# A change to a kernel

A Trainium2 kernel in raw Bass. Each change is traced through the code before it is run; then its result is given, and at the end why.

## The inputs

From the reference program:

~~~python
D_MODEL = 1024
BATCH = 1
SEQ = 256
DEPTH = 2
HEAD_DIM = 64
MIX_WIDTH = D_MODEL
DIFF_WIDTH = MIX_WIDTH // 2
MOBA_WIDTH = MIX_WIDTH - DIFF_WIDTH
DIFF_HEADS = DIFF_WIDTH // (2 * HEAD_DIM)
DIFF_V_DIM = 2 * HEAD_DIM
MOBA_HEADS = MOBA_WIDTH // HEAD_DIM
PROJ_WIDTH = 3 * DIFF_WIDTH + 3 * MOBA_WIDTH
N_BIAS_HEADS = DIFF_HEADS + MOBA_HEADS
D_FF = ((8 * D_MODEL // 3 + 127) // 128) * 128
CONV_WIDTH = 3
DIFF_Q_BLOCK = 128
MOBA_BLOCK = 256
MOBA_TOPK = 3
MOBA_Q_CHUNK = 64
REL_BUCKETS = 32
REL_MAX_EXACT = REL_BUCKETS // 2
REL_MAX_DISTANCE = 1024
NORM_EPS = 1e-6
GRID_W = 64
CTX_LEN = 256
MIX_WIDTH_2 = D_MODEL
A_HEADS = MIX_WIDTH_2 // (2 * HEAD_DIM)
A_WIDTH = A_HEADS * HEAD_DIM
DECAY_LORA = 64
ICLR_LORA = 64
GATE_LORA = 128
B_HEADS = MIX_WIDTH_2 // (2 * HEAD_DIM)
B_KV_HEADS = 2
WINDOW = 128
BLOCK = 128
C_HEADS = MIX_WIDTH_2 // (2 * HEAD_DIM)
NA_KH = 8
NA_KW = 16
NA_QC = 16
NA_KC = 32
D_HEADS = MIX_WIDTH_2 // (2 * HEAD_DIM)
D_KV_HEADS = 2
def setup_inputs(seed=0):
    out = dict(first_inputs(seed))
    for name, value in second_inputs(seed + 1).items():
        if name != "x":
            out[name + "_2"] = value
    return out
def setup_inputs(seed=0):
    import zlib
    import numpy as np
    out = dict(_drawn_inputs(seed))
    spreads = {}
    factors = {'ln_attn_g': 3.881,
     'qk_norm_g': 5.699,
     'diff_subln_g': 6.801,
     'ln_ffn_g': 4.736,
     'conv_b': 4.69,
     'g_post_mix_2': 13.652,
     'g_pre_ff_2': 11.17,
     'g_post_ff_2': 16.459,
     'a_w2_2': 22.273,
     'a_a0_2': 6.065,
     'a_gn_w_2': 24.531,
     'a_gn_b_2': 56.944,
     'b_sink_2': 45.798,
     'c_rpb_2': 10.391,
     'd_q_gain_2': 8.0,
     'd_k_gain_2': 8.0,
     'a_k_k_2': 2.757,
     'a_r_k_2': 4.145}
    for name, (base, spread) in spreads.items():
        noise = np.random.default_rng([zlib.crc32(name.encode()), seed]).standard_normal(out[name].shape)
        drawn = base * np.exp(spread * noise) if base else spread * noise
        out[name] = __import__('jax').numpy.asarray(drawn.astype(out[name].dtype))
    for name, factor in factors.items():
        out[name] = (out[name] * factor).astype(out[name].dtype)
    return out
~~~

## The kernel

This version passes the check below. Parts that the changes do not touch are left out, as marked.

~~~python
import math
from contextlib import ExitStack
import numpy as np
import concourse.bass as bass
from concourse import mybir
F32 = mybir.dt.float32
U8 = mybir.dt.uint8
R32 = mybir.dt.float32r
ALU = mybir.AluOpType
ACT = mybir.ActivationFunctionType
AX_X = mybir.AxisListType.X
P = 128
D = 1024
KT = D // P
SEQ = 256
TT = SEQ // P
DEPTH = 2
# ... lines 18 to 107 left out
def first_and_second_block(nc, I, consts, out):
    with ExitStack() as ctx:
        def sb(name, shape, dt=F32):
            return ctx.enter_context(nc.sbuf_tensor(name, shape, dt))
        made = {}
        def sem(name):
            if name not in made:
                made[name] = ctx.enter_context(nc.semaphore(name))
            return made[name]
# ... lines 117 to 130 left out
        arena = sb("arena", [P, n_arena + (HIGH + RAW) * SLOT])
# ... lines 132 to 144 left out
        ident, head_ones, flip64, ones = const("ident"), const("head_ones"), const("flip64"), const("ones")
# ... lines 146 to 154 left out
            def take(self, *shape):
                n = int(np.prod(shape))
                v = arena[:, self.at:self.at + n]
                self.at += n
                assert self.at <= self.end, self.at
                if len(shape) == 2:
                    v = v.rearrange("p (a b) -> p a b", a=shape[0])
                elif len(shape) == 3:
                    v = v.rearrange("p (a b c) -> p a b c", a=shape[0], b=shape[1])
                elif len(shape) == 4:
                    v = v.rearrange("p (a b c d) -> p a b c d", a=shape[0], b=shape[1], c=shape[2])
                return v
# ... lines 167 to 178 left out
        acc_at, tr_at, sc_at, val_at, grp_at = {}, {}, {}, {}, {}
        fills = [0, 0, 0, 0, 0]
        def stage(key, acc=0, tr=0, sc=0, val=0, grp=0):
            acc_at[key], tr_at[key], sc_at[key], val_at[key], grp_at[key] = fills
            for i, n in enumerate((acc, tr, sc, val, grp)):
                fills[i] += n
        acc_full, tr_full, sc_full = sem("acc_full"), sem("tr_full"), sem("sc_full")
# ... lines 186 to 189 left out
        POOLS = {"acc": (banks, acc_full, acc_drained), "tr": (trs, tr_full, tr_drained), "sc": (scs, sc_full, sc_drained),
# ... lines 191 to 193 left out
        def claim(pe, pool, f):
            b, _, drained = POOLS[pool]
            if f >= len(b):
                pe.wait_ge(drained[f % len(b)], f // len(b))
            return b[f % len(b)]
        def filled(eng, pool, f):
            b, full, _ = POOLS[pool]
            eng.wait_ge(full, f + 1)
            return b[f % len(b)]
        def drain(pool, f):
            _, _, drained = POOLS[pool]
            return drained[f % len(drained)]
        def wait_drained(eng, pool, f):
            _, _, drained = POOLS[pool]
            eng.wait_ge(drained[f % len(drained)], f // len(drained) + 1)
# ... lines 209 to 214 left out
        def r32(v):
            row = arena.shape[1]
            p0, at = v.offset // row, v.offset % row
            last = at + sum(step * (n - 1) for step, n in list(v.ap)[1:])
            i = max(n for n, a in enumerate(edges) if a <= at)
            assert last < edges[i + 1], (at, last)
            width = edges[i + 1] - edges[i]
            return bass.AP(tensor=windows[i][:, :].tensor, offset=p0 * width + at - edges[i], ap=[[width, v.ap[0][1]]] + list(v.ap)[1:])
# ... lines 223 to 287 left out
        def ahead_act(act, g):
            g = min(g, chunk_at["out2_0"] - 1) if held[0] else g
            while splits["high"] < len(split_chunks) and split_chunks[splits["high"]] <= g:
# ... lines 291 to 295 left out
                act.activation(r32(high_slot(c)[:, 0:size(c)]), raw_slot(c)[:, 0:size(c)], ACT.Copy).then_inc(high_made, 1)
                splits["high"] += 1
        def ahead_dve(dve, g):
            g = min(g, chunk_at["out2_0"] - 1) if held[1] else g
            while splits["low"] < len(split_chunks) and split_chunks[splits["low"]] <= g:
# ... lines 301 to 304 left out
                dve.tensor_tensor(r32(w), w, r32(high_slot(c)[:, 0:size(c)]), ALU.subtract).then_inc(split_made, 1)
# ... lines 306 to 316 left out
        LAT = [0, 1]
        ALL = [0, 1, 2, 3]
        LATS = [2, 3]
# ... lines 320 to 328 left out
        for l in range(DEPTH):
# ... lines 330 to 345 left out
            plan_tok(("out1", l), I["w_out"][l], KT, acc_at[("out1", l)], [LAT] * 2)
# ... lines 347 to 353 left out
            plan_tok(("down1", l), I["w_down"][l], FT, acc_at[("down1", l)], [LAT] * 2)
# ... lines 355 to 365 left out
            stage(("prep", j), sc=2, tr=2)
        stage("kT", tr=4)
        stage("qT", tr=4)
        stage("attBl", acc=16, tr=16 + 4, sc=8 + 4)
# ... lines 370 to 376 stand in the diff
            stage(("step", s), acc=12, tr=4, sc=4 * (LEVELS - 1))
            if s == NCH - 2:
                stage(("rwkv_turned", 0), tr=2)
            if s >= NCH - 2:
# ... lines 381 to 507 left out
        def norm_quarter(norm, tt, half):
            key, src, ready, gain, shift, dst = norm
            hi, lo = (v[:, 4 * half:4 * half + 4, tt * P:(tt + 1) * P] for v in dst)
            cols = [(4 * half + k, slice(k * P, (k + 1) * P)) for k in range(4)]
            return norm_fill(key, tt, half), hi, lo, cols
        def norm_high(act, norm, tt):
            key, src, ready, gain, shift, dst = norm
            if shift:
                f, hi, lo, cols = norm_quarter(norm, tt, 1)
# ... lines 517 to 520 left out
            for half in range(2):
                f, hi, lo, cols = norm_quarter(norm, tt, half)
# ... lines 523 to 530 left out
        def norm_shifted(dve, norm, tt):
            key, src, ready, gain, shift, dst = norm
            f, hi, lo, cols = norm_quarter(norm, tt, 0)
# ... lines 534 to 537 left out
        def norm_low(dve, norm, tt, half, shifted=False):
            key, src, ready, gain, shift, dst = norm
            f, hi, lo, cols = norm_quarter(norm, tt, half)
# ... lines 541 to 543 left out
            if shift:
                wait_drained(dve, *f)
                dve.tensor_tensor(r32(lo), lo, r32(hi), ALU.subtract).then_inc(mod_norm_done, 1)
# ... lines 547 to 623 left out
        def feat_gemm(pe, key, f, n, rhs, start=0):
            for i in range(start, n):
# ... lines 626 to 628 left out
                for kt in range(KT):
                    x = rhs(kt)
                    ins = mm3(pe, ps[:, 0:x[0].shape[1]], both(w, lambda v: v[:, kt, (i % 2) * P:(i % 2 + 1) * P]), x,
                              kt == 0, kt == KT - 1)
                ins.then_inc(acc_full, 1)
        att_max, att_comb, att_sunk = sem("att_max"), sem("att_comb"), sem("att_sunk")
# ... lines 635 to 641 stand in the diff
                self.prob, self.probT, self.bias, self.sink, self.neg_lam, self.diff = prob, probT, bias, sink, neg_lam, diff
# ... lines 643 to 655 stand in the diff
                self.neg_max, self.total, self.recip = (stats(2 * n) for _ in range(3))
                self.extra = stats(2 * n) if sink else None
                self.mix = stats(n) if neg_lam is not None else None
                self.tr, self.ada_tr, self.more = [], [], []
                f = tr_at[key]
                for u in range(n + 1):
                    if self.ada and u % 2 == 0 and u >= 2:
                        self.ada_tr.append(f)
                        f += 1
                    if u < n:
# ... lines 666 to 668 left out
                        if u < extra:
# ... lines 670 to 675 left out
            def values_at(self, u):
                return ("val", val_at[self.key] + u) if self.group is not None else ("sc", self.sc[u])
# ... lines 678 to 683 left out
            def turn(self, pe, u):
# ... lines 685 to 690 left out
                for i, f in enumerate(self.tr[u]):
# ... lines 692 to 694 left out
                    ins.then_inc(tr_full, 1)
            def values(self, pe, u):
# ... lines 697 to 708 left out
                ins.then_inc(POOLS[self.values_at(u)[0]][1], 1)
            def values_by_feature(self, pe, u, ps):
# ... lines 711 to 719 left out
                ins.then_inc(POOLS[self.values_at(u)[0]][1], 1)
# ... lines 721 to 780 left out
            def scaled_by_act(self, u):
                return self.group is not None and u < self.n - 2
            def outputs_act(self, act, u):
                f = self.values_at(u)
                ps, y = filled(act, *f), self.y(u)
                for m in range(1 if self.diff(u) else 2):
                    c = slice(0, P) if self.diff(u) else slice(m * HD, (m + 1) * HD)
                    ins = act.activation(y[:, c], ps[:, c], ACT.Copy, scale=self.recip[:, 2 * u + m:2 * u + m + 1])
                ins.then_inc(drain(*f), 1)
            def outputs(self, dve, u):
                f = self.values_at(u)
# ... lines 792 to 794 left out
                else:
                    ins = dve.tensor_tensor(self.y(u).rearrange("p (m e) -> p m e", m=2),
                                            ps[:, 0:P].rearrange("p (m e) -> p m e", m=2),
                                            self.recip[:, 2 * u:2 * u + 2].unsqueeze(2).broadcast_to([P, 2, HD]), ALU.mult)
# ... lines 799 to 817 stand in the diff
                    if u < self.n:
# ... lines 819 to 837 stand in the diff
            def exps(self, act, u):
                w = self.width(u)
                act.wait_ge(att_max, self.base + u + 1)
                if u >= 2:
                    act.wait_ge(tr_full, self.tr[u - 2][-1] + 1)
# ... lines 843 to 846 left out
                if self.sink:
                    for m in range(2):
                        h = self.sink(u) + m
                        act.activation(self.extra[:, 2 * u + m:2 * u + m + 1], bcast[:, 2 + h:3 + h], ACT.Exp,
                                       bias=self.neg_max[:, 2 * u + m:2 * u + m + 1]).then_inc(att_sunk, 1)
            def keep_turned(self, act, u):
                if u >= 2:
                    filled(act, *self.values_at(u - 2))
                n = len(self.blocks(u))
                for i, f in enumerate(self.tr[u]):
                    c0, c1 = 512 * i, min(512 * i + 512, P * n)
# ... lines 858 to 872 stand in the diff
                        self.keep_turned(act, u - 1)
                    if self.ada and u % 2 == 1:
                        ada_act(act, self, u // 2)
                    if self.group is not None and u == self.n - 1:
# ... lines 877 to 884 stand in the diff
        x_landed = [sem(f"x_landed{tt}") for tt in range(TT)]
        rows_landed, t5_stored, t5_landed = sem("rows_landed"), sem("t5_stored"), sem("t5_landed")
        silu_cleared = sem("silu_cleared")
        half_set, lam_prod, lam_exp, bcast_row, bcast_set, t5_vec_ready = (
# ... lines 889 to 892 left out
        def param_dmas(eng, groups, landed, part=slice(None)):
            eng.wait_ge(params_cleared, 2 if groups[-1] else 1)
            for g in groups:
                for i, (name, n) in list(enumerate(PARAM_GROUPS[g]))[part]:
                    r = sum(rows for _, rows in PARAM_GROUPS[g][:i])
                    src = I[name]
                    letters = "abcd"[:len(src.shape)]
                    flat = src.rearrange(" ".join(letters) + " -> (" + " ".join(letters) + ")") if len(letters) > 1 else src
                    if name in HALF_ROWS:
                        eng.dma_start(prow[r:r + n, g, :].rearrange("n (two c) -> n two c", two=2),
                                      flat.rearrange("(n c) -> n c", c=HD).unsqueeze(1).broadcast_to([n, 2, HD])).then_inc(landed, 16)
# ... lines 904 to 931 left out
        def setup_pe(pe):
            pe.wait_ge(ident_landed, 16)
            pe.wait_ge(params_landed, 16 * len(PARAM_GROUPS[0]))
            pe.transpose(claim(pe, "tr", tr_at["params"])[:, 0:P], prow[:, 0, :], ident).then_inc(tr_full, 1)
        LATER_FILLS = [range(1, 4), range(4, len(PARAM_GROUPS))]
        def later_params_pe(pe):
            pe.wait_ge(later_params_landed, 16 * sum(len(group) for group in PARAM_GROUPS[1:]))
            for i, groups in enumerate(LATER_FILLS):
# ... lines 940 to 942 left out
                ins.then_inc(tr_full, 1)
# ... lines 944 to 959 left out
            dve.tensor_copy(pcol[:, 0, :], filled(dve, "tr", f)[:, 0:P]).then_inc(drain("tr", f), 1)
# ... lines 961 to 963 left out
                dve.tensor_copy(pcol[:, groups[0]:groups[-1] + 1, :], filled(dve, "tr", f)[:, 0:n * P].rearrange("p (a b) -> p a b", a=n))\
# ... lines 965 to 984 left out
            dve.tensor_scalar(neg_sink[:, :], bcast[:, 2:10], -1.0, None, ALU.mult).then_inc(drain("sc", sc_at["bcast"]), 1)
            f = sc_at["t5"]
            dve.tensor_copy(t5_vec[0:N_BIAS, :], filled(dve, "sc", f)[0:N_BIAS, 0:384]).then_inc(drain("sc", f), 1)
# ... lines 988 to 1018 left out
        def ada_act(act, att, i):
            f = att.ada_fill(i)
            ps = filled(act, "sc", f)
            act.activation(mod_row[:, :], ps[:, :], ACT.Copy).then_inc(drain("sc", f), 1)
        def ada_turn(pe, att, i):
            wait_drained(pe, "sc", att.ada_fill(i))
# ... lines 1025 to 1027 left out
            ins.then_inc(tr_full, 1)
        def ada_dve(dve, att, i):
            l, c = att.ada[i] // N_ADA, att.ada[i] % N_ADA
            ps = filled(dve, "tr", att.ada_tr[i])
            dve.tensor_tensor(mod[:, l, 4 * c:4 * c + 4, :], ps[:, 0:8].rearrange("p (a b) -> p a b", a=4),
                              col("b_ada_2", 6 * KT * l + 4 * c, 4).unsqueeze(2).broadcast_to([P, 4, 2]), ALU.add)\
               .then_inc(drain("tr", att.ada_tr[i]), 1)
# ... lines 1035 to 1060 left out
        def group_act(act, g, row):
            f = grp_at[("group", g)]
            act.activation(row, filled(act, "grp", f)[:, :], ACT.Copy).then_inc(drain("grp", f), 1)
        def group_turn(pe, g, row):
# ... lines 1065 to 1068 left out
            ins.then_inc(tr_full, 1)
# ... lines 1070 to 1090 left out
        def qkv_pe(pe, l):
            norm = ("attn", l)
            g = chunk_at[("qkv", l)]
            for cb in range(6):
# ... lines 1095 to 1117 left out
                if cb in PREV:
                    for tt in range(TT):
# ... lines 1120 to 1125 left out
                        ins.then_inc(tr_full, 1)
# ... lines 1127 to 1130 left out
        def qkv_act(act, l):
            g = chunk_at[("qkv", l)]
            for cb in range(6):
                ahead_act(act, g + 2 * cb + HIGH)
                for tt in range(TT):
                    f = acc_at[("qkv", l)] + 2 * cb + tt
                    ps = filled(act, "acc", f)
                    if cb not in QK:
                        act.activation(vv[:, cb // 3, tt, :], ps[:, :], ACT.Copy).then_inc(drain("acc", f), 1)
# ... lines 1140 to 1154 left out
        def qkv_dve(dve, l):
            g = chunk_at[("qkv", l)]
            for cb in range(6):
                ahead_dve(dve, g + 2 * cb + HIGH)
                if cb in QK:
# ... lines 1160 to 1165 left out
                    for tt in range(TT):
# ... lines 1167 to 1170 left out
                        if u >= 2:
                            dve.wait_ge(tr_full, tr_at[("qkv", l)] + u - 1)
                        dve.tensor_tensor(qn[:, tt, :].rearrange("p (h e) -> p h e", e=HD),
                                          bank("acc", f)[:, :].rearrange("p (h e) -> p h e", e=HD),
                                          qk_rs[:, c:c + 8].unsqueeze(2).broadcast_to([P, 8, HD]), ALU.mult).then_inc(drain("acc", f), 1)
# ... lines 1176 to 1202 left out
        def subnorm_act(act, l, att):
            def hook(u):
                if 9 <= u <= 12:
                    for n in (2 * (u - 9), 2 * (u - 9) + 1):
                        wait_drained(act, *att.values_at(n))
# ... lines 1208 to 1210 left out
        def subnorm_dve(dve, l, att):
            def hook(u):
# ... lines 1213 to 1215 left out
                if u == 15:
                    dve.wait_ge(sub_rstd, l + 1)
                    for n in (6, 7):
                        wait_drained(dve, *att.values_at(n))
                    rs = sub_rs[:, :].rearrange("p (h t) -> p t h", t=TT)
                    for qt in range(TT):
                        y = y1[:, qt, 0:512].rearrange("p (h e) -> p h e", e=P)
                        dve.tensor_tensor(y, y, rs[:, qt, :].unsqueeze(2).broadcast_to([P, 4, P]), ALU.mult).then_inc(sub_scaled, 1)
# ... lines 1224 to 1227 left out
        def yT1_pe(pe, l, att):
            pe.wait_ge(sub_scaled, TT * (l + 1))
            for f in (att.n - 2, att.n - 1):
                wait_drained(pe, *att.values_at(f))
            for g in range(4):
# ... lines 1233 to 1238 left out
                ins.then_inc(tr_full, 1)
        def yT1_gain(l, g):
            return (sub_gain[:, l:l + 1] if g < 2 else 1.0)
        def yT1_act(act, l):
            act.wait_ge(sub_gain_set, 1)
            for g in range(4):
                ps = filled(act, "tr", tr_at[("yT1", l)] + g)
                dst = yT1[0][:, 2 * g:2 * g + 2, :].rearrange("p a b -> p (a b)")
                act.activation(r32(dst), ps[:, :], ACT.Identity, scale=yT1_gain(l, g)).then_inc(yT1_high, 1)
        def yT1_dve(dve, l):
            dve.wait_ge(sub_gain_set, 1)
            for g in range(4):
                f = tr_at[("yT1", l)] + g
                ps = filled(dve, "tr", f)
                hi, lo = (v[:, 2 * g:2 * g + 2, :].rearrange("p a b -> p (a b)") for v in yT1)
                dve.wait_ge(yT1_high, 4 * l + g + 1)
                dve.scalar_tensor_tensor(r32(lo), ps[:, :], yT1_gain(l, g), r32(hi), ALU.mult, ALU.subtract).then_inc(drain("tr", f), 1)
# ... lines 1256 to 1260 left out
        def add_dve(dve, key, kts, after=None):
# ... lines 1262 to 1297 left out
        def up1_act(act, l):
            for i in range(FT + 2):
# ... lines 1300 to 1312 left out
                if i >= 2:
                    act.wait_ge(g_full, n - 1)
                    act.activation(r32(gT[0][:, i - 2, :]), gT[1][:, i - 2, :], ACT.Copy).then_inc(g_high, 1)
# ... lines 1316 to 1332 left out
        def up1_pool(pool, l):
            for i in range(FT + 2):
# ... lines 1335 to 1338 left out
                if i >= 2:
                    pool.wait_ge(g_high, n - 1)
                    lo = gT[1][:, i - 2, :]
                    pool.tensor_tensor(r32(lo), lo, r32(gT[0][:, i - 2, :]), ALU.subtract).then_inc(g_done, 1)
        def down1_pe(pe, l):
# ... lines 1344 to 1346 left out
            tok_gemm(pe, ("down1", l), acc_at[("down1", l)], FT, [LAT] * 2,
# ... lines 1348 to 1350 left out
        r2 = Region(at1)
        uT = r2.take(KT, S2), r2.take(KT, S2)
        yT = uT
        at2 = r2.at
        pA = r2.take(AT, S2)
        lc1 = r2.take(4, S2)
        at_gap = r2.at
        v_tok = r2.take(4, P)
        r2.take(512)
        at_turned = r2.at
        k_tok = r2.take(4, 256)
        rope_t = r2.take(2, 512)
        rate0 = r2.take(4, S2)
        gate_cols = r2.take(P)
        r0 = Region(0)
        rate1 = r0.take(4, S2)
# ... lines 1367 to 1371 left out
        yB, qT = yT[0][:, 0:4, :], yT[0][:, 4:8, :]
        probBT = yT[1][:, 4:8, :].rearrange("p (a b) c -> p a (b c)", a=2)
        kT = yT[1][:, 0:2, :]
        half_way = at2 - 6 * 512 - at_lora
        probB = arena[:, at_lora:at_lora + 2 * half_way].rearrange("p (a r) -> p a r", a=2)[:, :, 0:2 * 512].rearrange("p a (m c) -> p a m c", m=2)
        def q_tok(tt):
            return q_lat[:, tt - TT, :] if tt >= TT else yB[:, tt, :]
# ... lines 1379 to 1487 left out
        def projB_pe(pe):
# ... lines 1489 to 1499 left out
            def among(block, k0, n):
                if k0 == 0:
# ... lines 1502 to 1505 left out
                    for i in range(2):
                        for d in range(2):
                            s = slice(d * 64, d * 64 + 64)
                            ps = claim(pe, "tr" if i else "sc", lora_fill(i, n, d))
                            pe.matmul(ps[:, :], lora[s, i, n * P:(n + 1) * P], pA[s, 12 + i, :], start=True, stop=True)\
                              .then_inc(tr_full if i else sc_full, 1)
                else:
# ... lines 1513 to 1518 left out
                    ins.then_inc(tr_full, 1)
# ... lines 1520 to 1522 left out
            for n, tt in enumerate(QUERIES):
# ... lines 1524 to 1529 left out
                ins.then_inc(tr_full, 1)
        def dup_heads(ps, n=2):
            return ps.rearrange("p (k e) -> p k e", k=2).unsqueeze(2).broadcast_to([P, 2, n, HD])
        def projB_act(act):
            def keys(block):
                for tt in ALL:
# ... lines 1536 to 1538 left out
                    act.activation(v_tok[:, tt, :], ps[:, P:2 * P], ACT.Copy).then_inc(drain("acc", f), 1)
            def queries(block):
                for n, tt in enumerate(QUERIES):
                    f = acc_at["projB"] + 4 + n
                    act.activation(q_tok(tt), filled(act, "acc", f)[:, :], ACT.Copy).then_inc(drain("acc", f), 1)
# ... lines 1544 to 1551 left out
            for tt in ALL:
                f = tr_at["kT"] + tt
                act.activation(kT[:, :, tt * P:(tt + 1) * P], filled(act, "tr", f)[:, 0:2 * P].rearrange("p (a b) -> p a b", a=2),
                               ACT.Copy).then_inc(drain("tr", f), 1)
            tok_walk(act, ahead_act, "projB_q", KT, 1, queries)
            for n, tt in enumerate(QUERIES):
                f = tr_at["qT"] + n
                act.activation(qT[:, :, tt * P:(tt + 1) * P], filled(act, "tr", f)[:, :].rearrange("p (a b) -> p a b", a=4),
                               ACT.Copy, scale=SCALE).then_inc(drain("tr", f), 1)
# ... lines 1561 to 1563 left out
            dve.tensor_scalar(kk_ss[:, :], filled(dve, "sc", f)[:, 0:32], 1e-24, None, ALU.max).then_inc(drain("sc", f), 1)
# ... lines 1565 to 1584 left out
            for n in range(TT):
                wait_drained(pe, "tr", tr_at["qT"] + n)
        def behind_zeros(zeros, bias):
            return bass.AP(tensor=zeros.tensor, offset=zeros.offset, ap=[list(zeros.ap[0]), [bias.offset - zeros.offset, 2], [1, SEQ]])
        def heads(x, u, m, cols):
# ... lines 1590 to 1632 stand in the diff
        by_chunk = lambda v: v.rearrange("p (j c) -> p j c", j=4)
        ORDER = [list(range(NCH)), [3, 2, 1, 0, 7, 6, 5, 4]]
        def kk_act(act):
            wait_drained(act, "acc", acc_at["projA"] + 7)
            for j in range(4):
# ... lines 1638 to 1644 left out
        def decays_dve(dve, d):
# ... lines 1646 to 1648 left out
            link(dve, dve.tensor_tensor(chunked, chunked, l_mid[d].unsqueeze(2).broadcast_to([P, 4 * NCH, CH]), ALU.subtract))
# ... lines 1650 to 1662 left out
        def under_latent_dve(dve):
            def hook(u):
# ... lines 1665 to 1668 left out
                if u == 8:
                    dve.wait_ge(kk_rn, 1)
                    dve.tensor_copy(kk_wide.rearrange("p j (b e) -> p (j b) e", e=HD), kk_rs[:, :].unsqueeze(2).broadcast_to([P, 32, HD]))                       .then_inc(kk_widened, 1)
            return hook
        def under_context_pe(pe, att):
            def hook(u):
# ... lines 1675 to 1688 left out
                ins.then_inc(tr_full, 1)
            return hook
        def under_context_act(act, att):
            def hook(u):
                i = u - 5
                if i >= 0:
# ... lines 1695 to 1697 left out
                    act.activation(v_turned[:, 2 * i:2 * i + 2, :, :].rearrange("p c j v -> p (c j v)"), filled(act, "tr", f)[:, :],
                                   ACT.Copy).then_inc(drain("tr", f), 1)
            return hook
        def under_context_dve(dve, att):
            def hook(u):
                j = u - 1
                if 0 <= j < 4:
# ... lines 1705 to 1707 left out
                    dve.tensor_tensor(kk[:, j, :], kk[:, j, :], ps[:, :], ALU.mult).then_inc(drain("tr", att.more[j]), 1)
            return hook
        def prep_pool(pool, att):
            pool.wait_ge(prep_done, 8)
            for d in range(2):
                for j in range(4):
                    wait_drained(pool, "tr", att.more[3 if d else j])
# ... lines 1715 to 1766 left out
        def step_bk(pool, d, s):
            q, sl = scans[d], chunk_cols(d, s)
            if s:
                pool.wait_ge(tr_full, turned_fill(s - 1, d, 1) + 1)
# ... lines 1771 to 1776 left out
        def step_identity(pool, d, s):
# ... lines 1778 to 1780 left out
            pool.tensor_copy(q.xt[:, :, :], eye64.unsqueeze(1).broadcast_to([P, 4, CH])).then_inc(xt_reset[d], 1)
# ... lines 1782 to 1797 left out
        def step_pe(pe, s):
            out4 = lambda ps, j: ps[:, j * CH:(j + 1) * CH]
            first_step = s == 0
# ... lines 1801 to 1808 left out
            def turn(d, i):
                x = (scans[d].bh, scans[d].kh)[i]
                blocks(claim(pe, "tr", turned_fill(s, d, i)), CH, lambda j: x[:, j, :], lambda j: eye64).then_inc(tr_full, 1)
            for d, q in enumerate(scans):
                pe.wait_ge(bk_done[d], 2 * s + 2)
                pe.wait_ge(ar_done[d], s + 1)
                for g in range(2):
                    ps = claim(pe, "acc", nq_fill(s, d, g))
                    for i in range(2):
                        for b, x in enumerate((q.bh, q.kh)):
# ... lines 1819 to 1826 stand in the diff
            for d, i in TURNS[:2]:
                turn(d, i)
            for lev in range(1, LEVELS):
                for d, q in enumerate(scans):
                    if lev == 1:
                        pe.wait_ge(x_set[d], s + 1)
                    if lev == 1 and first_step:
# ... lines 1834 to 1849 left out
            for d, q in enumerate(scans):
                if first_step:
# ... lines 1852 to 1889 left out
        def step_act(act, s):
            def keep_turned(d, i):
                q, f = scans[d], turned_fill(s, d, i)
                ps = filled(act, "tr", f)
                act.activation((q.b_tok, q.k_tok)[i], ps[:, 0:4 * CH].rearrange("p (j c) -> p j c", j=4), ACT.Copy).then_inc(drain("tr", f), 1)
            if s == 0:
                yTB_act(act, LATS)
                act.wait_ge(y_cleared, 2)
            if s == 1:
                n = mod_gates.shape[1]
                act.activation(gate_cols[0:n, :], filled(act, "tr", tr_at["gates"])[0:n, 0:P], ACT.Copy).then_inc(drain("tr", tr_at["gates"]), 1)
# ... lines 1901 to 1907 left out
            for d, i in TURNS[:2]:
                keep_turned(d, i)
            for lev in range(1, LEVELS):
                for d, q in enumerate(scans):
                    f = lev_fill(s, d, lev, 0)
                    ps = filled(act, "sc", f)
                    act.activation(cols_of(q.y, lev, d), cols_of(ps[:, 0:4 * CH], lev, d), ACT.Copy).then_inc(drain("sc", f), 1)
                if lev in (2, 3):
                    keep_turned(*TURNS[lev])
# ... lines 1917 to 1922 stand in the diff
                    act.activation((q.g if what == "g" else q.u)[:, :, :], filled(act, "acc", f)[:, 0:4 * CH].rearrange("p (j c) -> p j c", j=4),
                                   ACT.Copy).then_inc(drain("acc", f), 1)
                if what == "g" and s == NCH - 2:
                    y_affine_act(act, 0)
# ... lines 1927 to 1929 left out
        def step_dve(dve, s):
            for d, q in enumerate(scans):
                tri = const(f"tri{d}").unsqueeze(1).broadcast_to([P, 2, 4 * CH])
# ... lines 1933 to 1941 left out
                rows = pairs8[:, d, 0:HD // 2].unsqueeze(1).broadcast_to([P, 4, HD // 2])
                link(dve, dve.copy_predicated(pairs_of(q.xt), rows, pairs_of(q.nq[:, :, 0, :])))
                dve.transpose(q.x.rearrange("p j c -> p (j c)"), q.xt.rearrange("p j c -> p (j c)")).then_inc(x_set[d], 1)
            if s == 0:
                yTB_dve(dve, LATS)
# ... lines 1947 to 2040 left out
        def y_turned_pe(pe, hf):
            pe.wait_ge(y_normed, hf + 1)
            for jp in range(2):
# ... lines 2044 to 2049 left out
                ins.then_inc(tr_full, 1)
# ... lines 2051 to 2079 left out
            dve.tensor_tensor(x, pair(filled(dve, "sc", f)), cut(vf), ALU.mult).then_inc(drain("sc", f), 1)
# ... lines 2081 to 2083 left out
            dve.tensor_tensor(y, y, pair(filled(dve, "sc", f + 1)), ALU.mult).then_inc(drain("sc", f + 1), 1)
        def y_high_act(act, hf, jp):
            wait_drained(act, "sc", rwkv_fill(hf, jp, 1))
            act.activation(r32(stream_cols(yT[0], hf, 2 * jp, 2 * jp + 2)), stream_cols(y_full, hf, 2 * jp, 2 * jp + 2), ACT.Copy).then_inc(yA_high, 1)
        def y_low_pool(pool, hf, jp):
            pool.wait_ge(yA_high, 2 * hf + jp + 1)
            hi, lo = (stream_cols(v, hf, 2 * jp, 2 * jp + 2) for v in (yT[0], y_full))
            pool.tensor_tensor(r32(lo), lo, r32(hi), ALU.subtract).then_inc(yA_low, 1)
# ... lines 2092 to 2108 left out
        def out2_0_pe(pe):
            def among(block, k0, n):
                if (block, k0, n) == (0, 0, 0):
                    pe.wait_ge(yA_low, 2)
                    y_turned_pe(pe, 1)
                    rwkv_in_pe(pe, 1, 0)
                if (block, k0, n) == (0, 0, 1):
# ... lines 2116 to 2123 stand in the diff
        post_gated = sem("post_gated")
        posts = {}
        class Post:
            def __init__(self, key, l, w, streams, o, gate, squares=None, product=None, kts=None):
# ... lines 2128 to 2130 left out
                self.tiles = [(s, (h_ctx if s else h_lat)[:, t, :]) for s in streams for t in range(TT)]
                n = len(self.tiles)
# ... lines 2133 to 2137 left out
                self.tiles_before = sum(len(p.tiles) for p in posts.values())
                posts[key] = self
            def gate_out(self, sp):
                for i, s in enumerate(self.streams):
                    at = 2 * KT * (2 * self.l + self.w)
                    sp.dma_start(gate_rows[self.rows_before + i].rearrange("(k p) -> k p", p=P),
                                 gate_cols[at + s:at + 2 * KT:2, :]).then_inc(gates_stored, 16)
# ... lines 2145 to 2267 left out
            def updated(self, eng, stream=0, tt=TT - 1):
                eng.wait_ge(h_updated, self.tiles_before + len(self.tiles) - (TT if stream else 0) - (TT - 1 - tt))
        hid_squared, hid_high, hid_ready = sem("hid_squared"), sem("hid_high"), sem("hid_ready")
        def hidden_act(act, key, n0, n, place):
            for i in range(n + 1):
                if i < n:
                    f = acc_at[key] + i
                    lo = place(i)[1]
                    ps = filled(act, "acc", f)
                    act.activation(lo, ps[:, 0:lo.shape[1]], ACT.Relu).then_inc(drain("acc", f), 1)
                if i:
                    hi, lo = place(i - 1)
                    act.wait_ge(hid_squared, n0 + i)
                    act.activation(r32(hi), lo, ACT.Copy).then_inc(hid_high, 1)
                if i < n and i % 2:
                    ahead_act(act, chunk_at[key] + i // 2 + HIGH)
        def hidden_dve(dve, key, n0, n, place):
            for i in range(n + 1):
                if i < n:
                    lo = place(i)[1]
                    wait_drained(dve, "acc", acc_at[key] + i)
                    dve.tensor_tensor(lo, lo, lo, ALU.mult).then_inc(hid_squared, 1)
                if i:
                    hi, lo = place(i - 1)
                    dve.wait_ge(hid_high, n0 + i)
                    dve.tensor_tensor(r32(lo), lo, r32(hi), ALU.subtract).then_inc(hid_ready, 1)
# ... lines 2294 to 2412 left out
            dve.tensor_tensor(pair(near_rows(near, 4 * qt + n)), pair(filled(dve, "sc", f)[:, :]), win, ALU.add).then_inc(drain("sc", f), 1)
# ... lines 2414 to 2430 left out
        def proj1_act(act):
            for i in range(4):
                act.activation(ckT[:, i, :], filled(act, "acc", PK + i)[:, :], ACT.Copy).then_inc(drain("acc", PK + i), 1)
                if i % 2:
                    ahead_act(act, chunk_at["proj1_k"] + i // 2 + HIGH)
            for i in range(4):
                act.activation(cqT[:, i, :], filled(act, "acc", PQ + i)[:, 0:SEQ], ACT.Copy, scale=SCALE).then_inc(drain("acc", PQ + i), 1)
                if i % 2:
                    ahead_act(act, chunk_at["proj1"] + i // 2 + HIGH)
            def c_values(block):
                for tt in ALL:
                    act.activation(cv_tok[:, tt, :], filled(act, "acc", PV + tt)[:, :], ACT.Copy).then_inc(drain("acc", PV + tt), 1)
# ... lines 2443 to 2458 left out
            for n, (x, f, nh, c, lat) in enumerate(D_UNITS):
                if n >= 2:
                    t = tr_at["proj1"] + n
                    act.activation(dkT[:, :, (n - 2) * P:(n - 1) * P], filled(act, "tr", t)[:, 0:2 * P].rearrange("p (a b) -> p a b", a=2),
                                   ACT.Copy).then_inc(drain("tr", t), 1)
                else:
                    t = tr_at["proj1"] + n
                    act.activation(dqT[:, :, n * P:(n + 1) * P], filled(act, "tr", t)[:, :].rearrange("p (a b) -> p a b", a=4),
                                   ACT.Copy, scale=SCALE).then_inc(drain("tr", t), 1)
# ... lines 2468 to 2499 left out
        def attC():
            return Attention("attC", 8, lambda u, m: heads(cqT, u, m, slice((u % 2) * P, (u % 2 + 1) * P)),
                             lambda u, m: heads(ckT, u, m, slice(0, S2)), lambda u: S2,
                             lambda u, m, kb: cv_tok[:, kb, (2 * (u // 2) + m) * HD:(2 * (u // 2) + m + 1) * HD],
                             None, prob2, prob2T, turned=features2(0), spread=spread2,
                             bias=lambda u, m: behind_zeros(no_near, near[u % 2][:, 2 * (u // 2) + m, :]))
        def attD():
            return Attention("attD", 8, lambda u, m: heads(dqT, u, m, slice((u % 2) * P, (u % 2 + 1) * P)),
                             lambda u, m: dkT[m * HD:(m + 1) * HD, kv_of(u), :], lambda u: S2,
                             lambda u, m, kb: dv_tok[:, kb, kv_of(u) * HD:(kv_of(u) + 1) * HD],
                             None, prob2, prob2T, turned=features2(4), spread=spread2)
        att = {("att1", l): att1(l) for l in range(DEPTH)}
        att_bl, att_bc, att_c, att_d = attBl(), attBc(), attC(), attD()
# ... lines 2513 to 2516 left out
        def ctx_ready(eng, tt=TT - 1):
# ... lines 2518 to 2542 left out
        def post_pool(pool, post, norms):
            tiles = [(norm[0], tt) for norm in norms for tt in range(TT)]
# ... lines 2545 to 2575 left out
        def _(sp):
            first_sync_dma(sp)
            for g in range(len(chunks)):
# ... lines 2579 to 2601 left out
                if g == chunk_at["ff1_1"]:
                    sp.wait_ge(tr_full, tr_at["proj1"] + 6)
# ... lines 2604 to 2698 left out
        def _(pe):
            setup_pe(pe)
            for l in range(DEPTH):
# ... lines 2702 to 2711 left out
                att[("att1", l)].tensor(pe)
                yT1_pe(pe, l, att[("att1", l)])
# ... lines 2714 to 2721 left out
            projA_pe(pe)
            projB_pe(pe)
            projB_wait(pe)
            att_bl.tensor(pe)
# ... lines 2726 to 2732 stand in the diff
            ff0_tensor(pe, ff0)
            proj1_pe(pe)
            for n in (4, 5):
                wait_drained(pe, "tr", tr_at["proj1"] + n)
# ... lines 2737 to 2740 left out
            tok_gemm(pe, "out2_1", mix1.f0, KT, [LAT] * 2, mix_lhs(yT2), lambda n: pe.wait_ge(att_low, 2 * n))
# ... lines 2742 to 2830 left out
        consts.append(nc.dram_tensor(name, a.shape, mybir.dt.from_np(a.dtype), kind="ExternalInput").ap())
# ... lines 2832 to 2835 left out
~~~

## The check

Each version is built for the chip and then run in the instruction-level simulator with its race detector on. The run must end, and the outputs must be finite and agree with the reference within bounds. A version can fail by a data race, a semaphore race, a deadlock, NaN or inf, wrong values, a read of memory that it has not written, or a refusal by the build. The simulator fills memory that was never written with NaN and refuses most reads of bytes that still belong to an earlier tile. The race detector takes semaphore waits and drains, with what follows from them, as order. Queue order serves between TensorE's matmuls and transposes, except in the row-tile case below; on another engine it does not order a compute instruction's write after an earlier compute instruction's read, whatever the distance. It also counts as data races, when nothing orders them, two engines on one PSUM bank and 32-partition quadrant, reads included; two matmuls from different row tiles of one tiling mode into one bank and quadrant; and two Pool instructions in which different Q7 cores both read or both write the same 16 partitions, the cores being counted from each operand's start partition. A wait on an engine's compute instruction covers its earlier compute instructions. Most reads of SBUF or PSUM bytes last written under another tensor's name are refused, padding included.

## Change 1, to the kernel above

~~~diff
--- before.py
+++ after.py
@@ -370,7 +370,6 @@
         plan_ada(range(16, 20), lambda n: sc_at["attBl"] + 3 * n)
         stage("attBc", acc=16, tr=8 + 4 + 8, sc=8 + 4)
         plan_ada(range(20, 24), lambda n: sc_at["attBc"] + 3 * n)
-        stage("yTB", tr=4)
         for s in range(NCH):
             if s == 1:
                 stage("gates", tr=1)
@@ -635,7 +634,7 @@
         att_units = [0]
         sunk_units = [0]
         att_spread, att_high, att_low = sem("att_spread"), sem("att_high"), sem("att_low")
-        featured_units = [0]
+        featured_units = [0, 0]
         class Attention:
             def __init__(self, key, n, q, k, width, v, y, prob, probT, bias=None, sink=None, neg_lam=None, diff=lambda u: False, ada=None, following=None, extra=0, group=None, turned=None, spread=None):
                 self.key, self.n, self.q, self.k, self.width, self.v, self.y = key, n, q, k, width, v, y
@@ -643,13 +642,16 @@
                 self.following = following
                 self.group = group
                 self.turned, self.spread = turned, spread
+                self.halves = turned is not None and len(turned(0)) == 2
                 self.ada = list(ada) if ada is not None else []
                 self.sc = [sc_at[key] + u + (u // 2 + 1 if self.ada else 0) for u in range(n)]
                 self.base = att_units[0]
                 att_units[0] += n
-                self.featured = featured_units[0]
+                self.featured, self.split_units = featured_units
                 if turned:
                     featured_units[0] += n
+                if self.halves:
+                    featured_units[1] += n
                 self.sunk = sunk_units[0]
                 if sink:
                     sunk_units[0] += n
@@ -799,19 +801,22 @@
                 ins.then_inc(drain(*f), 1)
             def outputs_by_feature(self, dve, u):
                 f = self.values_at(u)
-                ps, spread = filled(dve, *f), self.spread[:, u % 2, :]
+                n = self.spread.shape[1]
+                ps, spread = filled(dve, *f), self.spread[:, u % n, :]
+                if u and n == 1:
+                    wait_drained(dve, *self.values_at(u - 1))
                 dve.tensor_copy(spread, ps[:, P:2 * P]).then_inc(att_spread, 1)
-                if u:
+                if u and self.halves:
                     self.low_by_feature(dve, u - 1)
                 dve.wait_ge(att_spread, self.featured + u + 1)
-                dve.tensor_tensor(self.turned(u)[1], ps[:, 0:P], spread, ALU.mult).then_inc(drain(*f), 1)
+                dve.tensor_tensor(self.turned(u)[-1], ps[:, 0:P], spread, ALU.mult).then_inc(drain(*f), 1)
             def high_by_feature(self, act, u):
                 wait_drained(act, *self.values_at(u))
                 hi, lo = self.turned(u)
                 act.activation(r32(hi), lo, ACT.Copy).then_inc(att_high, 1)
             def low_by_feature(self, dve, u):
                 hi, lo = self.turned(u)
-                dve.wait_ge(att_high, self.featured + u + 1)
+                dve.wait_ge(att_high, self.split_units + u + 1)
                 dve.tensor_tensor(r32(lo), lo, r32(hi), ALU.subtract).then_inc(att_low, 1)
             def vector(self, dve, hook=None):
                 for u in range(self.n + 2):
@@ -819,19 +824,17 @@
                         self.maxima(dve, u)
                     if 1 <= u <= self.n:
                         self.combine(dve, u - 1)
-                    if self.turned:
-                        if u >= 2:
-                            self.outputs_by_feature(dve, u - 2)
-                        continue
                     if u == self.n and self.following is not None:
                         ahead_dve(dve, self.following)
-                    if u >= 2 and not self.scaled_by_act(u - 2):
+                    if u >= 2 and self.turned:
+                        self.outputs_by_feature(dve, u - 2)
+                    elif u >= 2 and not self.scaled_by_act(u - 2):
                         self.outputs(dve, u - 2)
                     if self.ada and u % 2 == 1 and u >= 3:
                         ada_dve(dve, self, u // 2 - 1)
                     if hook:
                         hook(u)
-                if self.turned:
+                if self.halves:
                     self.low_by_feature(dve, self.n - 1)
                 if self.group is not None:
                     group_dve(dve, self.group)
@@ -858,15 +861,9 @@
                     act.activation(self.probT[:, u % 2, c0:c1], filled(act, "tr", f)[:, 0:c1 - c0], ACT.Copy)\
                        .then_inc(drain("tr", f), 1)
             def scalar(self, act, hook=None):
-                for u in range(self.n + (3 if self.turned else 1)):
+                for u in range(self.n + 1):
                     if u < self.n:
                         self.exps(act, u)
-                    if self.turned:
-                        if 1 <= u <= self.n:
-                            self.keep_turned(act, u - 1)
-                        if u >= 3:
-                            self.high_by_feature(act, u - 3)
-                        continue
                     if u >= 2 and self.scaled_by_act(u - 2):
                         self.outputs_act(act, u - 2)
                     if u >= 1:
@@ -877,8 +874,13 @@
                         group_act(act, self.group, mod_row)
                     if u >= self.n - 1 and self.following is not None:
                         ahead_act(act, self.following + u - self.n + 1)
+                    if u >= 3 and self.halves:
+                        self.high_by_feature(act, u - 3)
                     if hook:
                         hook(u)
+                if self.halves:
+                    for u in (self.n - 2, self.n - 1):
+                        self.high_by_feature(act, u)
         ident_landed, later_params_landed = sem("ident_landed"), sem("later_params_landed")
         params_cleared, params_landed, first_landed, keep_landed = (
             sem("params_cleared"), sem("params_landed"), sem("first_landed"), sem("keep_landed"))
@@ -1590,43 +1592,29 @@
             return x[m * HD:(m + 1) * HD, u // 2, cols]
         def kv_of(u):
             return u // 4
+        def featuresB(c0):
+            return lambda u: (yB[:, u // 2, c0 + (u % 2) * P:c0 + (u % 2 + 1) * P],)
         def attBl():
             return Attention("attBl", 8, lambda u, m: heads(qT, u, m, slice(SEQ + (u % 2) * P, SEQ + (u % 2 + 1) * P)),
                              lambda u, m: kT[m * HD:(m + 1) * HD, kv_of(u), :], lambda u: S2,
                              lambda u, m, kb: v_tok[:, kb, kv_of(u) * HD:(kv_of(u) + 1) * HD],
-                             lambda u: yB[:, 2 + u % 2, (u // 2) * P:(u // 2 + 1) * P], probB, probBT,
+                             None, probB, probBT, turned=featuresB(SEQ), spread=gate_cols.unsqueeze(1),
                              bias=lambda u, m: behind_zeros(const("no_bias"), const("band")[:, (u % 2) * SEQ:(u % 2 + 1) * SEQ]), sink=lambda u: 2 * (u // 2), ada=range(16, 20))
         def attBc():
             return Attention("attBc", 8, lambda u, m: heads(qT, u, m, slice((u % 2) * P, (u % 2 + 1) * P)),
                              lambda u, m: kT[m * HD:(m + 1) * HD, kv_of(u), 0:SEQ], lambda u: SEQ,
                              lambda u, m, kb: v_tok[:, kb, kv_of(u) * HD:(kv_of(u) + 1) * HD],
-                             lambda u: yB[:, u % 2, (u // 2) * P:(u // 2 + 1) * P], probB, probBT, sink=lambda u: 2 * (u // 2), ada=range(20, 24), extra=8)
-        yTB_high = sem("yTB_high")
-        def yTB_pe(pe, atts):
-            for att in atts:
-                for u in (6, 7):
-                    wait_drained(pe, "sc", att.sc[u])
-            for tt in LAT:
-                yTB_turn(pe, tt)
-        def yTB_turn(pe, *tiles):
-            for tt in tiles:
-                f = tr_at["yTB"] + tt
-                ps = claim(pe, "tr", f)
-                for j in range(4):
-                    ins = pe.transpose(ps[:, j * P:(j + 1) * P], yB[:, tt, j * P:(j + 1) * P], ident)
-                ins.then_inc(tr_full, 1)
+                             None, probB, probBT, turned=featuresB(0), spread=gate_cols.unsqueeze(1), sink=lambda u: 2 * (u // 2), ada=range(20, 24), extra=8)
+        yTB_high, yTB_low = sem("yTB_high"), sem("yTB_low")
         def yTB_act(act, tiles):
             for tt in tiles:
-                ps = filled(act, "tr", tr_at["yTB"] + tt)
-                act.activation(r32(yT[0][:, 4:8, tt * P:(tt + 1) * P]), ps[:, :].rearrange("p (a b) -> p a b", a=4),
-                               ACT.Copy).then_inc(yTB_high, 1)
+                wait_drained(act, "sc", (att_bl if tt >= TT else att_bc).sc[6 + tt % TT])
+                act.activation(r32(yT[0][:, 4:8, tt * P:(tt + 1) * P]), yB[:, :, tt * P:(tt + 1) * P], ACT.Copy).then_inc(yTB_high, 1)
         def yTB_dve(dve, tiles):
             for tt in tiles:
-                f = tr_at["yTB"] + tt
-                ps = filled(dve, "tr", f)
                 dve.wait_ge(yTB_high, tt + 1)
                 hi, lo = (v[:, 4:8, tt * P:(tt + 1) * P] for v in yT)
-                dve.tensor_tensor(r32(lo), ps[:, :].rearrange("p (a b) -> p a b", a=4), r32(hi), ALU.subtract).then_inc(drain("tr", f), 1)
+                dve.tensor_tensor(r32(lo), yB[:, :, tt * P:(tt + 1) * P], r32(hi), ALU.subtract).then_inc(yTB_low, 1)
         y_cleared = sem("y_cleared")
         cum_done, decay_ready, prep_done = sem("cum_done"), sem("decay_ready"), sem("prep_done")
         l_mid, l_end, l_step, f_step = ([stats(4 * NCH) for _ in range(2)] for _ in range(4))
@@ -1819,8 +1807,6 @@
                             ins = by_head(ps[:, (2 * i + b) * P:(2 * i + b + 1) * P], x[:, 2 * g + i, :],
                                           q.ar[:, s % 2, 2 * g + i, :, :].rearrange("p a t -> p (a t)"))
                     ins.then_inc(acc_full, 1)
-            if first_step:
-                yTB_turn(pe, *LATS)
             if s == 1:
                 pe.wait_ge(mod_ready, 2 * DEPTH)
                 pe.transpose(claim(pe, "tr", tr_at["gates"])[0:mod_gates.shape[1], 0:P], mod_gates, ident).then_inc(tr_full, 1)
@@ -1917,6 +1903,8 @@
                 if lev == 2 and s + 1 < NCH:
                     for d in range(2):
                         step_exps(act, d, s + 1)
+            if s == 0:
+                act.wait_ge(yTB_low, 2 * TT)
             for what in "gu":
                 for d, q in enumerate(scans):
                     f = chain_fill(s, d, what)
@@ -2116,8 +2104,7 @@
                     rwkv_in_pe(pe, 1, 1)
                 if (block, k0, n) == (0, 0, 2):
                     pe.wait_ge(yA_low, 4)
-            for tt in (2, 3):
-                wait_drained(pe, "tr", tr_at["yTB"] + tt)
+            pe.wait_ge(yTB_low, 2 * TT)
             tok_gemm(pe, "out2_0", mix0.f0, KT, [ALL] * 2, mix_lhs(yT), before=among, pieces=PIECES)
         gates_stored, post_squared, post_mean, post_rstd, h_updated = (
             sem("gates_stored"), sem("post_squared"), sem("post_mean"), sem("post_rstd"), sem("h_updated"))
@@ -2726,7 +2713,6 @@
             for n in LATS:
                 wait_drained(pe, "tr", tr_at["qT"] + n)
             att_bc.tensor(pe, under_context_pe(pe, att_bc))
-            yTB_pe(pe, (att_bl, att_bc))
             for s in range(NCH):
                 step_pe(pe, s)
             out2_0_pe(pe)
~~~

### Trace

1. Hunks in order.
- `stage("yTB", tr=4)` goes, so later tr fills drop by 4.
- `featured_units` becomes a pair, with `halves` and `split_units`.
- `outputs_by_feature` takes a spread of depth `n`, skips the low half unless `halves`, and writes `turned(u)[-1]`.
- `low_by_feature` counts with `split_units`.
- `vector` and `scalar` lose their `continue` paths, so turned units also run ada, hooks and `following`.
- attBl and attBc become turned, writing `yB[:, u // 2, ...]` with `gate_cols` as spread.
- `yTB_pe` and `yTB_turn` go. `yTB_act` and `yTB_dve` read yB in SBUF, and `yTB_low` replaces the tr drains.
- `step_act` at s=0 and `out2_0_pe` wait on `yTB_low`. Two PE calls go.

2. Do the counters agree? Construction order is att1, attBl, attBc, attC, attD. `featured` is 0, 8, 16, 24 for the last four, and DVE adds one `att_spread` per unit. attBc u=0 waits for 9, its own copy being the ninth. `split_units` is 0 for attC and 8 for attD, because featuresB returns one element and `halves` is false for B. Thus `att_high` and `att_low` still count only attC and attD, and `pe.wait_ge(att_low, 2 * n)` keeps its meaning.

3. The `scalar` loop for attC, n=8: the old loop ran u=0..10 with `high(u-3)`. The new one gives high(0) at u=3 and high(5) at u=8, then 6 and 7 after the loop. In `vector`, the final low(7) follows outputs(7) at u=9 as before. att1 has `turned` None, so `halves` is False and the `elif` keeps its old condition.

4. Is the one-slot spread safe inside one attention? Unit u copies `ps[:, P:2 * P]` into gate_cols. The earlier reader is the `tensor_tensor` of u-1, whose `.then_inc(drain(*f), 1)` is awaited by `wait_drained(dve, *self.values_at(u - 1))`. For u=1 that is its own earlier instruction, already issued, so it cannot block. Read after write is covered by `att_spread`.

5. Across the two attentions the guard `if u and n == 1` skips u=0. Does attBc's first copy race with attBl u=7's read of gate_cols? DVE queue order gives no credit for a write after a read. attBl fills, relative to its sc base b: u=7 is b+7+4=b+11. attBc units 0, 1, 2 are b+13, b+14, b+16. outputs(0) stands in loop trip 2, after `maxima(dve, 2)`, which must follow the scores in b+16. With at most five sc banks, PE has by then claimed the successor of b+11 in its bank, and `claim` waits for that drain. The path is DVE drain, PE wait, `sc_full`, DVE wait. The length of `scs` is left out; eight PSUM banks shared among several pools make more than five implausible.

6. yB as a destination: attBl now writes `yB[:, 0..3, 256:512]`, including rows 0 and 1 that held `q_tok(0)` and `q_tok(1)`. Their readers are the PE transposes in `projB_pe`, issued before `att_bl.tensor(pe)`. DVE writes only after a PE increment from att_bl's values. The PSUM page of the Trainium skill says matmuls start and complete in program order, so the transposes are finished. The ACT write of q_tok precedes them through a PE wait. Those bytes are free.

7. Layout: unit u goes to chunk u//2, columns c0+(u%2)*128, features on partitions. The old token layout had `(u // 2) * P` as feature start and was transposed into chunk j, so the same block lands in the same place. `heads` takes m*64 inside chunk u//2, consistent with that.

8. `yTB_act` overwrites qT (`yT[0][:, 4:8]`) at columns tt*128. For tt=0 it waits for the drain of `att_bc.sc[6]`. Columns 0:128 of qT are read by even units and columns 0:128 of yB are written by even units, the last being u=6 in both cases. tt=1 pairs with u=7. tt=2 and 3 pair with `att_bl.sc[6]` and `sc[7]`, whose columns start at 256. Each wait covers the exact last writer and last reader.

9. `yTB_dve` writes lo into `yT[1][:, 4:8, ...]`, which is probBT. At tt=0 this takes in chunk 6, holding unit 7's probabilities, while ACT's wait reached only unit 6. Could PE still be reading them? The removed PE transposes gave this order formerly. DVE itself runs `filled(dve, *f)` for unit 7 in outputs(7), which waits for PE's values, before anything after `att_bc.vector`. The LAT call is in left-out lines; the old version needed it after unit 7's outputs, since `yTB_pe` waited for those drains. ACT's probBT writes precede the PE reads. No race appears.

10. Names and operands: yB is written and read under the arena name without r32, while hi is written and read through r32. The shapes [P,4,128] match on both sides. `gate_cols.unsqueeze(1)` is [P,1,128], so `spread[:, 0, :]` is legal. Only one DVE operand is in PSUM, so the rule of the Trainium skill's PSUM page on one PSUM input holds.

11. gate_cols is later written by ACT at s=1. ACT has by then waited for `att_bc.sc[7]`, which follows DVE's last read. Before attBl, gate_cols has its own `r2.take(P)` after rate0. v_turned takes 8*256 = 2048 elements; placed at `at_turned` it would end before rate0. Its declaration and any other overlay are left out.

12. Waits for ever? ACT at s=0 waits for `yTB_low` 4 before "gu". DVE reaches `yTB_dve(dve, LATS)` after x_set, needing PE's nq, Pool's `xt_reset` and `yTB_high` 3 and 4, which ACT raised at the start of s=0. The level 1 copies before "gu" need x_set, also earlier. No cycle forms. `out2_0_pe` waits for 4, which LAT and LATS together supply.

13. The removed PE turn at s=0 also ordered yB's reads before later writers. The surviving reader is DVE; ACT's g and u writes come after `act.wait_ge(yTB_low, 2 * TT)`. Scan buffers written before that point could matter only if they lie in yB columns 256:512, and their places are left out. The tr numbering shifts evenly through `stage`, and the printed uses of "yTB" are all gone.

14. `tensor` is unprinted, so its handling of ada and hooks for turned units cannot be confirmed. Nothing printed shows a skip.

15. No printed line yields a fault. The riskiest new access is attBc's first write of gate_cols, closed by `pe.wait_ge(drained[f % len(b)], f // len(b))` ahead of the scores that `maxima` waits for. The residual risk is an unseen overlay of yB or gate_cols. The forecast is a pass.

Verdict before the run: it passes the check (chance of passing: 73 in 100).

### Result

The version passed the check.

## Why change 1 passed

A near version failed with a data race:

~~~text
RaceCondition: Single-core race (core 0)
WRITE(arena) without proper synchronization with prior op WRITE(arena) which is Activation instruction #664, but this WRITE is only synchronized with Activation instructions through #663.
Prior Instruction I-2582 : ACT Activation wait:S[sc_full]>=12 out=[dt.float32@arena_set+23552:[[42760, 128], [1, 512]]] in=[dt.float32@sc1_set:[[512, 128], [1, 512]], 0, 1, 0] func=ActivationFunctionType.Copy  update:S[sc_drained1]++1
Current Instruction I-19474 : DVE TensorCopy wait:S[sc_full]>=13 out=[dt.float32@arena_set+23552:[[42760, 128], [1, 128]]] in=[dt.float32@sc0_set+128:[[512, 128], [1, 128]]]  update:S[att_spread]++1
~~~

From that version to this one:

~~~diff
--- before.py
+++ after.py
@@ -802,5 +802,8 @@
             def outputs_by_feature(self, dve, u):
                 f = self.values_at(u)
-                ps, spread = filled(dve, *f), self.spread[:, u % 2, :]
+                n = self.spread.shape[1]
+                ps, spread = filled(dve, *f), self.spread[:, u % n, :]
+                if u and n == 1:
+                    wait_drained(dve, *self.values_at(u - 1))
                 dve.tensor_copy(spread, ps[:, P:2 * P]).then_inc(att_spread, 1)
                 if u and self.halves:
@@ -1356,5 +1359,5 @@
         at_gap = r2.at
         v_tok = r2.take(4, P)
-        spreadB = r2.take(512)[:, 0:2 * P].rearrange("p (a b) -> p a b", a=2)
+        r2.take(512)
         at_turned = r2.at
         k_tok = r2.take(4, 256)
@@ -1596,5 +1599,5 @@
                              lambda u, m: kT[m * HD:(m + 1) * HD, kv_of(u), :], lambda u: S2,
                              lambda u, m, kb: v_tok[:, kb, kv_of(u) * HD:(kv_of(u) + 1) * HD],
-                             None, probB, probBT, turned=featuresB(SEQ), spread=spreadB,
+                             None, probB, probBT, turned=featuresB(SEQ), spread=gate_cols.unsqueeze(1),
                              bias=lambda u, m: behind_zeros(const("no_bias"), const("band")[:, (u % 2) * SEQ:(u % 2 + 1) * SEQ]), sink=lambda u: 2 * (u // 2), ada=range(16, 20))
         def attBc():
@@ -1602,5 +1605,5 @@
                              lambda u, m: kT[m * HD:(m + 1) * HD, kv_of(u), 0:SEQ], lambda u: SEQ,
                              lambda u, m, kb: v_tok[:, kb, kv_of(u) * HD:(kv_of(u) + 1) * HD],
-                             None, probB, probBT, turned=featuresB(0), spread=spreadB, sink=lambda u: 2 * (u // 2), ada=range(20, 24), extra=8)
+                             None, probB, probBT, turned=featuresB(0), spread=gate_cols.unsqueeze(1), sink=lambda u: 2 * (u // 2), ada=range(20, 24), extra=8)
         yTB_high, yTB_low = sem("yTB_high"), sem("yTB_low")
         def yTB_act(act, tiles):
~~~

The easiest place to break is the spread buffer: DVE writes it while other work goes on, so it needs bytes that no engine touches meanwhile. `spread=gate_cols.unsqueeze(1)` uses the separate `r2.take(P)`; it is one slot deep, so unit u may not overwrite it before unit u-1's multiply has read it. `wait_drained(dve, *self.values_at(u - 1))` orders that, as DVE queue order does not by the stated race rule. Between attBl and attBc the wait is skipped, but unit 0's own `filled` covers it: with two sc banks, PE's `claim` for b+13 waits for the drain of b+11, attBl's unit 7.

The near version used `spreadB`, cut from the bare `r2.take(512)`. Its message pairs an ACT copy of 512 columns from sc1 (`sc_full`>=12, fill 11) with a DVE TensorCopy of 128 columns from sc0 (`sc_full`>=13, fill 12) at the same arena offset. Fill 11 fits attBl's first ada fill and fill 12 its unit 0 (the sc base itself is left out), so ACT is very likely `ada_act` writing `mod_row`, whose declaration is left out. DVE's wait reaches ACT only through #663, not #664. The deciding rule is from the checker: two writes to the same bytes by different engines need a semaphore path.

On a chip. No chip run of this version is shown, and a pass in the simulator leaves that open.

The trace in hindsight. The forecast was right. Step 11's separate take is what answers the near version's fault; step 4's drain wait makes the single slot safe. Step 5 is false in "must follow the scores in b+16": by `values_at`, b+16 is unit 2's values fill. Its "at most five sc banks" was a guess; the message has fill 11 in sc1 and fill 12 in sc0, hence two banks, and unit 0's own fill b+13 closes the question. Step 15 repeats the error in "ahead of the scores that `maxima` waits for": the claim of b+13 stands ahead of unit 0's values, for which `filled` waits. Step 13 is false in "The surviving reader is DVE": `yTB_act` reads yB too; `dve.wait_ge(yTB_high, tt + 1)` places that read before `yTB_low`. Steps 9, 11, 13 and 14 rested on left-out calls, places or `tensor`. The pass settles the overlay doubts on gate_cols and yB for this checker only.

To carry over. When a scratch operand moves to other arena bytes, check every engine's writer of those bytes in the same phase; if the new place has fewer slots, check that each overwrite waits for the previous slot's last reader, also across the boundary between two users.
